# A change to a kernel

A Trainium2 kernel in Tile for eight cores. Each change is traced through the code before it is run; then its result is given, and at the end why.

## The inputs

From the reference program:

~~~python
D_MODEL = 1024
BATCH = 1
SEQ = 512
DEPTH = 2
DEC_BATCH = 1
DEC_SEQ = 512
PAST_LEN = 128
N_MIXERS = 2
N_RET_LAYERS = (DEPTH + 1) // 2
N_ATT_LAYERS = DEPTH // 2
GRID_W = 64
ROPE_THETA = 10000.0
EPS = 1e-6
RET_HEADS = 4
RET_DK = D_MODEL // RET_HEADS
RET_DV = 2 * D_MODEL // RET_HEADS
RET_CHUNK = 128
RET_IN = 2 * RET_HEADS * RET_DK + 2 * RET_HEADS * RET_DV
ATT_HD = 128
ATT_Q_HEADS = D_MODEL // ATT_HD
ATT_KV_HEADS = 2
ATT_GROUP = ATT_Q_HEADS // ATT_KV_HEADS
ATT_IN = (ATT_Q_HEADS + 2 * ATT_KV_HEADS) * ATT_HD
ATT_BLOCK = 128
D_FF = 4 * D_MODEL
kernel_name = 'hybrid_retention_gqa_adaln_encoder'
_drawn_inputs = setup_float32
def setup_float32(seed: int = 0) -> dict:
    key = jax.random.key(0)
    ks = jax.random.split(key, 18)
    f32 = jnp.float32
    def nrm(k, shape, fan_in):
        return jax.random.normal(k, shape, f32) * (fan_in ** -0.5)
    gam_f = 1.0 - 2.0 ** (-5.0 - np.arange(RET_HEADS))
    gam = np.stack([gam_f, gam_f[::-1]])
    base = jnp.asarray(np.log(gam / (1.0 - gam)), f32)
    ret_decay = base[None] + 0.1 * jax.random.normal(ks[9], (N_RET_LAYERS, 2, RET_HEADS), f32)
    return {
        'x_prompt': jax.random.normal(ks[0], (BATCH, SEQ, D_MODEL), f32),
        'x_sample': jax.random.normal(ks[1], (DEC_BATCH, DEC_SEQ, D_MODEL), f32),
        'c_prompt': jax.random.normal(ks[2], (BATCH, D_MODEL), f32),
        'c_sample': jax.random.normal(ks[3], (DEC_BATCH, D_MODEL), f32),
        'mod_w': nrm(ks[4], (DEPTH, D_MODEL, 6 * D_MODEL), D_MODEL),
        'mod_b': 0.02 * jax.random.normal(ks[5], (DEPTH, 6 * D_MODEL), f32),
        'norm1_g': 1.0 + 0.05 * jax.random.normal(ks[6], (DEPTH, D_MODEL), f32),
        'norm2_g': 1.0 + 0.05 * jax.random.normal(ks[7], (DEPTH, D_MODEL), f32),
        'ret_w_in': nrm(ks[8], (N_RET_LAYERS, D_MODEL, RET_IN), D_MODEL),
        'ret_decay': ret_decay,
        'ret_w_out': nrm(ks[10], (N_RET_LAYERS, RET_HEADS * RET_DV, D_MODEL), RET_HEADS * RET_DV),
        'att_w_in': nrm(ks[11], (N_ATT_LAYERS, D_MODEL, ATT_IN), D_MODEL),
        'att_q_gain': 1.0 + 0.05 * jax.random.normal(ks[12], (N_ATT_LAYERS, ATT_HD), f32),
        'att_k_gain': 1.0 + 0.05 * jax.random.normal(ks[13], (N_ATT_LAYERS, ATT_HD), f32),
        'att_w_out': nrm(ks[14], (N_ATT_LAYERS, ATT_Q_HEADS * ATT_HD, D_MODEL), ATT_Q_HEADS * ATT_HD),
        'mlp_w1': nrm(ks[15], (DEPTH, D_MODEL, D_FF), D_MODEL),
        'mlp_w2': nrm(ks[16], (DEPTH, D_FF, D_MODEL), D_FF),
        'final_g': 1.0 + 0.05 * jax.random.normal(ks[17], (D_MODEL,), f32),
    }
def setup_float32(seed=0):
    import zlib
    import numpy as np
    out = dict(_drawn_inputs(seed))
    spreads = {}
    factors = {'att_q_gain': 8.0, 'att_k_gain': 8.0}
    for name, (base, spread) in spreads.items():
        noise = np.random.default_rng([zlib.crc32(name.encode()), seed]).standard_normal(out[name].shape)
        drawn = base * np.exp(spread * noise) if base else spread * noise
        out[name] = __import__('jax').numpy.asarray(drawn.astype(out[name].dtype))
    for name, factor in factors.items():
        out[name] = (out[name] * factor).astype(out[name].dtype)
    return out
def setup_inputs():
    return {k: jnp.asarray(v).astype(jnp.bfloat16) for k, v in setup_float32(0).items()}
~~~

## The kernel

This version passes the check below. Parts that the changes do not touch are left out, as marked.

~~~python
import math
from contextlib import ExitStack
import ml_dtypes
import numpy as np
from concourse import bass, mybir
from concourse.libnrt import PhysicalAddress, get_dma_mask_from_physical, logical_to_physical_core_id
BF = mybir.dt.bfloat16
F32 = mybir.dt.float32
AF = mybir.ActivationFunctionType
ALU = mybir.AluOpType
AX = mybir.AxisListType
RSQ = AF.Abs_reciprocal_sqrt
POOL = mybir.EngineType.Pool
P = 128
D = 1024
EPS = 1e-6
NSLOT = 10
DEPTH = 4
PACE = 1900
LN16 = math.log(16.0)
def input_shard_spec():
    every = ("core_a", "core_b", "hbm")
    return {
        "x_prompt": (None, "core_b", None),
        "x_sample": (None, "core_b", None),
        "c_prompt": (None, every),
        "c_sample": (None, every),
        "mod_w": (None, every, None),
        "ret_w_out": (None, "hbm", None),
        "att_w_out": (None, "hbm", None),
        "mlp_w1": (None, None, "hbm"),
    }
# ... lines 33 to 76 left out
def kernel(tc, ins, outs):
    nc = tc.nc
    V, S, T, G = nc.vector, nc.scalar, nc.tensor, nc.gpsimd
    def act(out, in_, func=AF.Identity, bias=0.0, scale=1.0, **kw):
        return S.activation(out, in_, func, bias=bias, scale=scale, **kw)
# ... lines 82 to 84 left out
    NB, NF = tb_np.shape[1], tf_np.shape[2]
    with ExitStack() as es:
# ... lines 87 to 89 left out
        tp = es.enter_context(tc.sbuf_pool(name="tp", bufs=2))
# ... lines 91 to 93 left out
        spin_ps = psD.tile([P, 512], F32, name="spin")
        zeros = cst.tile([P, P], BF, name="zeros")
        V.memset(zeros[:], 0.0)
        def spin(n):
            for _ in range(n):
                T.matmul(
                    spin_ps[:].rearrange("p (a b) -> p a b", a=4),
                    zeros[:],
                    zeros[:].unsqueeze(1).to_broadcast([P, 4, P]),
                    start=True,
                    stop=True,
                )
        def pa(dt=F32):
            return psA.tile([P, 512 if dt == F32 else 1024], dt, tag="a", name="a")
        def pb(dt=F32):
            return psB.tile([P, 512 if dt == F32 else 1024], dt, tag="b", name="b")
        def c_(shape, dt, name):
            return cst.tile(shape, dt, name=name)
# ... lines 112 to 122 left out
        sum_s = c_([P, 3], F32, "sum_s")
        ident = tb[:, 0:P]
        permR = tb[:, 2 * P : 3 * P]
        permA = tb[:, 3 * P : 4 * P]
        ones = tb[:, P : 2 * P]
        csm = c_([P, 2], BF, "csm")
        mwA = wp.tile([P, 2048], BF, tag="w", name="mwA")
        nc.sync.dma_start(out=mwA[:, 0:512], in_=ins["mod_w"][0][:, 0:512])
        S.dma_start(out=csm[:, 0:1], in_=ins["c_prompt"].ap().rearrange("o p -> p o"))
        G.dma_start(out=csm[:, 1:2], in_=ins["c_sample"].ap().rearrange("o p -> p o"))
# ... lines 133 to 153 left out
        xin = wp.tile([P, 2, D], BF, tag="w", name="xin")
# ... lines 155 to 159 left out
        G.dma_start(out=dec[:], in_=ins["ret_decay"][0:1].rearrange("o d h -> o (d h)").to_broadcast([P, 8]))
        G.dma_start(out=vrow[0:96], in_=ins["mod_b"].ap().rearrange("l (b p) -> (l b) p", p=P))
        G.dma_start(out=vrow[96:112], in_=ins["norm1_g"].ap().rearrange("l (b p) -> (l b) p", p=P))
        G.dma_start(out=vrow[112:128], in_=ins["norm2_g"].ap().rearrange("l (b p) -> (l b) p", p=P))
        order, chunks, pend = ["mwA", "xin"], {"mwA": {"done": False}, "xin": {"done": False}}, []
        state = {"next": 2, "cols": 0, "last": None, "loads": [], "hold": False}
        def chunk(name, shape, pieces):
            chunks[name] = {"shape": shape, "pieces": pieces, "tile": None, "done": False, "n": len(order)}
            order.append(name)
        def kpieces(src, kn, n=4):
            q = kn // n
            return [((slice(None), slice(i * q, (i + 1) * q)), src[:, i * q : (i + 1) * q]) for i in range(n)]
        def emit_piece(gate):
            if not pend:
                while state["next"] < len(order):
# ... lines 175 to 178 left out
                    c["tile"] = wp.tile(c["shape"], BF, tag="w", name=nm)
# ... lines 180 to 186 left out
            if gate is not None:
                tc.add_manual_dep(
# ... lines 189 to 191 left out
            if len(state["loads"]) >= depth:
                tc.add_manual_dep(
# ... lines 194 to 200 left out
        def need(nm):
            c = chunks[nm]
            while c["tile"] is None or any(p[0] == nm for p in pend):
                assert emit_piece(None), nm
            return c["tile"]
        def done(*nms):
            for nm in nms:
                chunks[nm]["done"] = True
        def mm(out, l, r, start, stop, n=P):
            i = T.matmul(out, l, r, start=start, stop=stop)
            state["cols"] += n
            state["last"] = i
            if state["cols"] >= PACE and not state["hold"]:
                state["cols"] -= PACE
                emit_piece(i)
            return i
        def hold(on):
            state["hold"] = on
            state["cols"] = min(state["cols"], 5 * PACE)
        def tr(out, in_):
            state["cols"] += P
            return T.transpose(out, in_, ident)
        win = ins["ret_w_in"][0].rearrange("(k p) n -> p k n", p=P)
        chunk("k", [P, 8, 512], kpieces(win[:, :, bass.ds(w * 512 + 1024, 512)], 8))
# ... lines 225 to 270 left out
        cc = es.enter_context(
            tc.collective(
                replica_groups=[list(range(8))],
                shared_outs=[rA[:], rB[:], rC[0][:], rC[1][:], st_r[:], kv_r[:], fin_r[:], sum_r[:]] + [rx[i][t][:] for i in range(2) for t in range(2)],
                sems=40,
            )
# ... lines 277 to 297 left out
        def arrive(h, ns=1800):
            cc.wait_inc(h[0], 16, acquire=[h[1]], expected_ns=ns)
# ... lines 300 to 326 left out
        V.tensor_scalar(csf[:], csf[:], 1.0, None, op0=ALU.add)
        V.reciprocal(csf[:], csf[:])
        V.tensor_tensor(csf[:], csf[:], csm[:], op=ALU.mult)
        V.tensor_copy(csil[:, :, 0], csf[:])
# ... lines 331 to 335 left out
        def mod_part(srcs, recv, n, nm):
            ps = pa()
            for b, src in enumerate(srcs):
                mm(ps[:, 4 * b : 4 * b + 4], src, csil4, True, True, n=64)
            mine = c_([P, 2 * n], F32, nm)
            def rest():
                V.tensor_reduce(mine[:], ps[:, 0 : 4 * n].rearrange("p (c h) -> p c h", h=2), axis=AX.X, op=ALU.add)
                return spread(recv, mine[:])
            return rest
        semA = mod_part([mwA[:, b * P : (b + 1) * P] for b in range(16)], rA, 16, "mineA")()
        done("mwA")
        def gated_by(ld, inst):
            tc.add_manual_dep(
                ld.ins, inst.ins.name, mybir.DependencyInfo(mybir.DependencyClass.Sync, mybir.DependencyReason.DATA), reason="pace"
            )
# ... lines 351 to 363 left out
        G.dma_start(out=vrow2[0:1], in_=ins["att_q_gain"].ap())
        G.dma_start(out=vrow2[1:2], in_=ins["att_k_gain"].ap())
        G.dma_start(out=vrow2[2:10], in_=ins["final_g"].ap().rearrange("(b p) -> b p", p=P))
# ... lines 367 to 369 left out
        pv = pb()
        T.matmul(pv[:, 0:P], vrow[:], ident, start=True, stop=True)
        V.tensor_copy(vec[:], pv[:, 0:P])
        junk = tp.tile([P, D], BF, tag="yn", name="junk")
# ... lines 374 to 378 left out
        def x_raw(tt, half, ps):
            for d in range(4):
                dd = half * 4 + d
                T.matmul(ps[:, d * P : (d + 1) * P], xin[:, tt, dd * P : (dd + 1) * P], ident, start=True, stop=True)
            return ps
        def x_evac(tt, half, ps, on_v):
            dst = x[:, half * 4 : half * 4 + 4, tt * P : (tt + 1) * P]
            src = ps[:].rearrange("p (d n) -> p d n", d=4)
            if on_v:
                V.tensor_copy(dst, src)
            else:
                act(dst, src, AF.Copy)
        def diag_rs(tt):
            dgr = tp.tile([P, P], BF, tag="dgr", name="dgr")
            V.tensor_scalar(dgr[:], ident, rstd0[:, tt : tt + 1], None, op0=ALU.mult)
            return dgr
        def x_scaled(tt, dgr):
            pss = [pa(), pa()]
            for d in range(8):
                o = (d // 2) * P
                T.matmul(pss[d % 2][:, o : o + P], xin[:, tt, d * P : (d + 1) * P], dgr[:], start=True, stop=True)
            return pss
# ... lines 401 to 405 left out
        mod = c_([P, 96], F32, "mod")
        def finish_mod(sem, recv, lo, n, ns, mid=None):
            cc.wait_inc(sem, 14, acquire=[recv[:]], expected_ns=ns)
            t1 = tp.tile([P, 96], F32, tag="modt", name="modt")
            V.tensor_reduce(t1[:, 0 : 2 * n], recv[:].rearrange("p r c -> p c r"), axis=AX.X, op=ALU.add)
            if mid:
                mid()
            tv = t1[:, 0 : 2 * n].rearrange("p (b s) -> p s b", s=2)
            t2 = tp.tile([P, 48], F32, tag="modu", name="modu")
            V.scalar_tensor_tensor(t2[:, 0:n], tv[:, 0], sel_ns, vec[:, lo : lo + n], op0=ALU.mult, op1=ALU.add)
            V.scalar_tensor_tensor(mod[:, lo : lo + n], tv[:, 1], sel_s, t2[:, 0:n], op0=ALU.mult, op1=ALU.add)
        gain = c_([P, 4, 8], F32, "gain")
        def mk_gain(i):
            layer, which = i // 2, i % 2
            b = layer * 48 + which * 24
            g0 = 96 + which * 16 + layer * 8
            V.scalar_tensor_tensor(
                gain[:, i], mod[:, b + 8 : b + 16], 1.0, vec[:, g0 : g0 + 8], op0=ALU.add, op1=ALU.mult
            )
        def shift(i):
            b = (i // 2) * 48 + (i % 2) * 24
            return mod[:, b : b + 8]
        def gate(i):
            b = (i // 2) * 48 + (i % 2) * 24 + 16
            return mod[:, b : b + 8]
        class Sums:
            def __init__(self, tt, o=None, pe=False, xb=None):
                self.tt, self.o, self.q, self.ps, self.sq, self.pe = tt, o, 0, None, [], pe
                self.sl = slice(tt * P, (tt + 1) * P)
                self.xb = xb
            def dst(self, ds):
                return x[:, ds, self.sl] if self.xb is None else self.xb[:, ds]
            def add(self):
                o, q = self.o, self.q
                self.q += 1
                if self.pe:
                    out_add(o, 1)
                else:
                    qs = slice(q * 2, q * 2 + 2)
                    arrive(o["h"][q])
                    V.tensor_tensor(self.dst(qs), x[:, qs, self.sl], rx[o["i"]][self.tt][:, qs], op=ALU.add)
            def square(self, q, eng=None):
                qs = slice(q * 2, q * 2 + 2)
                sq = tp.tile([P, 2, P], BF, tag="sq", name="sq", bufs=4)
                if eng is None:
                    act(sq[:], self.dst(qs), AF.Square)
                else:
                    eng.tensor_tensor(sq[:], x[:, qs, self.sl], x[:, qs, self.sl], op=ALU.mult)
                self.sq.append((q, sq))
            def last(self, d, sq):
                o, k = self.o, 6 + d
                arrive(o["h"][3][d])
                V.tensor_tensor(self.dst(k), x[:, k, self.sl], rx[o["i"]][self.tt][:, k], op=ALU.add)
                act(sq[:, d], self.dst(k), AF.Square)
            def pre(self, n=1, eng=None):
                for _ in range(n):
                    self.add()
                    self.square(self.q - 1, eng)
            def mms(self, col=False):
                if self.ps is None:
                    self.ps = pb()
                for q, sq in self.sq:
                    for d in range(2):
                        k = q * 2 + d
                        if col:
                            T.matmul(self.ps[:, 0:1], sq[:, d], oneD[:, 0:1], start=k == 0, stop=k == 7)
                        else:
                            T.matmul(self.ps[:, 0:P], oneD[:], sq[:, d], start=k == 0, stop=k == 7)
                self.sq = []
            def rs(self, col=False, fn=None):
                return (fn or rsqrt_of)(self.ps[:, 0 : 1 if col else P])
        def rsqrt_of(ps, scale=1.0, eps=None):
            n = ps.shape[-1]
            if n > 8:
                r = tp.tile([P, P], F32, tag="rs", name="rs")
            else:
                r = tp.tile([P, 8], F32, tag="rc", name="rc", bufs=4)
            act(r[:, 0:n], ps, RSQ, bias=(eps or eps_t)[:], scale=scale)
            return r[:, 0:n]
        def rsqrt_exp(ps, scale=1.0, eps=None):
            n = ps.shape[-1]
            r = tp.tile([P, P], F32, tag="rs", name="rs") if n > 8 else tp.tile([P, 8], F32, tag="rc", name="rc", bufs=4)
            act(r[:, 0:n], ps, AF.Ln, bias=(eps or eps_t)[:], scale=scale)
            act(r[:, 0:n], r[:, 0:n], AF.Exp, scale=-0.5)
            return r[:, 0:n]
        def norm_h_steps(i, tt, rs):
            sl = slice(tt * P, (tt + 1) * P)
            h = tp.tile([P, 8, P], BF, tag="h", name="h", bufs=3)
            def scale(q):
                t1 = tp.tile([P, 2, P], F32, tag="ht", name="ht", bufs=3)
                V.tensor_tensor(
                    t1[:], x[:, q * 2 : q * 2 + 2, sl], rs.unsqueeze(1).to_broadcast([P, 2, P]), op=ALU.mult
                )
                return t1
# ... lines 500 to 507 left out
        def norm_h(i, tt, rs, mid=None):
            for q, h in enumerate(norm_h_steps(i, tt, rs)):
                if mid and q in mid:
                    mid[q]()
            return h
        sent = [None, None]
        def out_begin(i, tt):
            sent_wait(tt)
            snd = tp.tile([P, 8, P], BF, tag="snd", name="snd")
            sent[tt] = o = {"snd": snd, "h": [], "i": i, "tt": tt, "ps": [], "mine": [], "n": 0}
            return o
        def sent_wait(tt):
            if sent[tt]:
                cc.wait_inc(out_local[tt], 16 * sent[tt]["n"], acquire_for_writing=[sent[tt]["snd"][:]], block_collective=True)
        def out_dma(o, bs):
            i, tt = o["i"], o["tt"]
            n = o["n"]
            o["n"] += 1
            return send(rx[i][tt][:, bs], o["snd"][:, bs], 1, out_sems[i % 2][tt][n], out_local[tt])
        def out_pair(o, p, fn, mid=None):
            ps = pa()
            for d in range(2):
                fn(ps[:, d * P : (d + 1) * P], p * 2 + d)
                if mid and d == 0:
                    mid()
            o["ps"].append((p, ps))
        def out_mine(o):
            i, tt = o["i"], o["tt"]
            sl = slice(tt * P, (tt + 1) * P)
            for p, ps in o["mine"]:
                for d in range(2):
                    k = p * 2 + d
                    V.scalar_tensor_tensor(
                        x[:, k, sl], ps[:, d * P : (d + 1) * P], gate(i)[:, k : k + 1], x[:, k, sl], op0=ALU.mult, op1=ALU.add
                    )
            o["mine"] = []
        def out_evac(o, add=True, n=4):
            i, tt, snd = o["i"], o["tt"], o["snd"]
            for p, ps in o["ps"][:n]:
                for d in range(2):
                    k = p * 2 + d
                    act(snd[:, k], ps[:, d * P : (d + 1) * P], AF.Copy, scale=gate(i)[:, k : k + 1])
                hs = slice(p * 2, p * 2 + 2)
                o["h"].append(out_dma(o, hs))
                o["mine"].append((p, ps))
                if add:
                    out_mine(o)
            o["ps"] = o["ps"][n:]
        def out_last(o, fn, k):
            i, tt, snd = o["i"], o["tt"], o["snd"]
            sl = slice(tt * P, (tt + 1) * P)
            ps = pa()
            fn(ps[:, 0:P], k)
            def evac():
                act(snd[:, k], ps[:, 0:P], AF.Copy, scale=gate(i)[:, k : k + 1])
                o["h"][3:] = [(o["h"][3] if len(o["h"]) > 3 else []) + [out_dma(o, k)]]
                V.scalar_tensor_tensor(x[:, k, sl], ps[:, 0:P], gate(i)[:, k : k + 1], x[:, k, sl], op0=ALU.mult, op1=ALU.add)
            return evac
        def out_send(o):
            i, tt, snd = o["i"], o["tt"], o["snd"]
            for p, ps in o["ps"]:
                hs = slice(p * 2, p * 2 + 2)
                act(snd[:, hs].rearrange("p a b -> p (a b)"), ps[:, 0 : 2 * P], AF.Copy)
                o["h"].append(out_dma(o, hs))
            o["ps"] = []
        def out_add(o, n):
            i, tt = o["i"], o["tt"]
            sl = slice(tt * P, (tt + 1) * P)
            for _ in range(n):
                p = o["added"] = o.get("added", -1) + 1
                ps = pa()
                hs = slice(p * 2, p * 2 + 2)
                T.matmul(ps[:, 0 : 2 * P], ident, o["snd"][:, hs].rearrange("p a b -> p (a b)"), start=True, stop=False)
                arrive(o["h"][p])
                T.matmul(
                    ps[:, 0 : 2 * P], ident, rx[i][tt][:, hs].rearrange("p a b -> p (a b)"), start=False, stop=True
                )
                for d in range(2):
# ... lines 586 to 589 left out
        def ksteps(ps, parts, fill=None, ks=range(8)):
            for k in ks:
                for m, (l, r) in enumerate(parts):
                    mm(ps[:, m * P : (m + 1) * P], l(k), r(k), k == 0 and m == 0, k == 7 and m == len(parts) - 1)
                if fill and k in fill:
                    fill[k]()
# ... lines 596 to 602 left out
        def h_first(tt, ks=range(8)):
            if 0 in ks:
                hr[tt] = tp.tile([P, 8, P], BF, tag="h", name="h", bufs=3)
            h = hr[tt]
            for k in ks:
                src = xsc[tt][k % 2][:, (k // 2) * P : (k // 2 + 1) * P]
                if k % 2 == 0:
                    V.tensor_scalar(h[:, k], src, gain[:, 0, k : k + 1], shift(0)[:, k : k + 1], op0=ALU.mult, op1=ALU.add)
                else:
                    act(h[:, k], src, bias=shift(0)[:, k : k + 1], scale=gain[:, 0, k : k + 1])
# ... lines 613 to 615 left out
        def k_tile(tt, ps=None, ks=range(8)):
            ps = ps or pa()
            ksteps(ps, [(lambda k, m=m: wk[:, k, m * P : (m + 1) * P], lambda k: hr[tt][:, k]) for m in range(4)], None, ks)
            return ps
        lgv = lg8[:].rearrange("p (d w h) -> p d w h", d=2, w=2)
        lg = rp.tile([P, 4], F32, name="lg")
        lk = rp.tile([P, 2], F32, name="lk")
        lq = rp.tile([P, 2], F32, name="lq")
        def select(out, a, b, sa, sb, nm, shape):
            t1 = rp.tile(shape, F32, name=nm + "a")
            t2 = rp.tile(shape, F32, name=nm + "b")
            G.tensor_scalar(t1[:], a, sa, None, op0=ALU.mult)
            G.tensor_scalar(t2[:], b, sb, None, op0=ALU.mult)
            G.tensor_tensor(out, t1[:], t2[:], op=ALU.add)
        rcs = rp.tile([P, 2, 256], F32, name="rcs")
        rsn = rp.tile([P, 2, 256], F32, name="rsn")
# ... lines 632 to 640 left out
        kT = rp.tile([P, 2, 2, 256], BF, name="kT")
        qT = rp.tile([P, 2, 2, 256], BF, name="qT")
        qx = rp.tile([P, 2, 2, 256], BF, name="qx")
        def hdn(ap):
            return ap.rearrange("p (h d n) -> p h d n", h=2, d=2)
        def raw_of(ps):
            raw = tp.tile([P, 512], BF, tag="raw", name="raw")
            act(raw[:], ps[:], AF.Copy)
            return raw
        def rope_perm0(raw):
            pr = pa()
            mm(pr[:], permR, raw[:], True, True, n=512)
            return pr
        def rope_cos(ps, tt):
            t1 = tp.tile([P, 512], F32, tag="t1", name="t1")
            V.tensor_tensor(
                hdn(t1[:]),
                hdn(ps[:]),
                rcs[:, :, tt * P : (tt + 1) * P].unsqueeze(1).to_broadcast([P, 2, 2, P]),
                op=ALU.mult,
            )
            return t1
        def rope_sin(t1, pr, tt, dst):
            t2 = tp.tile([P, 512], F32, tag="t2", name="t2")
            V.tensor_tensor(
                hdn(t2[:]),
                hdn(pr[:]),
                rsn[:, :, tt * P : (tt + 1) * P].unsqueeze(1).to_broadcast([P, 2, 2, P]),
                op=ALU.mult,
            )
            V.tensor_tensor(dst[:, :, :, tt * P : (tt + 1) * P], hdn(t1[:]), hdn(t2[:]), op=ALU.add)
# ... lines 672 to 683 left out
        kw = rp.tile([P, 2, 2], F32, name="kw")
        qw = rp.tile([P, 2, 256], F32, name="qw")
        D3 = rp.tile([P, 2, 384], F32, name="D3")
        v = rp.tile([P, 2, 1024], BF, name="v")
        vw = rp.tile([P, 2, 1024], BF, tag="vw", name="vw")
        def proj_tok(nm, lt):
            wt = need(nm)
            ps = pa()
            for k in range(8):
                mm(ps[:], hr[lt][:, k], wt[:, k], k == 0, k == 7, n=512)
            return ps
        def v_evac(ps, lt, hd):
            act(v[:, lt, hd * 512 : (hd + 1) * 512], ps[:], AF.Copy)
            V.tensor_scalar(vw[:, lt, hd * 512 : (hd + 1) * 512], ps[:], kw[:, hd, lt : lt + 1], None, op0=ALU.mult)
        def decay_exps(hd):
            act(qw[:, hd], tf[:, 144:400], AF.Exp, scale=lq[:, hd : hd + 1], bias=nl16[:])
            dt1 = rp.tile([P, 384], F32, tag="dt1", name="dt1")
            G.tensor_scalar(dt1[:], tb[:, 4 * P : 7 * P], lg[:, hd : hd + 1], None, op0=ALU.mult)
            dt2 = rp.tile([P, 384], F32, tag="dt2", name="dt2")
            G.tensor_scalar(dt2[:], tb[:, 7 * P : 10 * P], lg[:, 2 + hd : 3 + hd], None, op0=ALU.mult)
            G.tensor_tensor(dt2[:], dt1[:], dt2[:], op=ALU.add)
            return lambda: act(D3[:, hd], dt2[:], AF.Exp, bias=nl16[:])
# ... lines 706 to 734 left out
        ktok = rp.tile([P, 2, 2, 256], BF, name="ktok")
# ... lines 736 to 753 left out
        pv2 = pb()
        T.matmul(pv2[:, 0:P], vrow2[:], ident, start=True, stop=True)
        V.tensor_copy(vec2[:], pv2[:, 0:16])
        nc.sync.dma_start(out=tf[:, 400:912], in_=tfv[:, 400:912])
        st_s = rp.tile([P, 2, 2, 512], BF, name="st_s")
# ... lines 759 to 775 left out
        sg = rp.tile([P, 2, 1024], BF, tag="vw", name="sg")
        def g_proj(lt, hd):
            ps = proj_tok(f"g{hd}", lt)
            act(sg[:, lt, hd * 512 : (hd + 1) * 512], ps[:], AF.Silu)
        wq = need("q")
        def q_tile(tt):
            ps = pa()
            for m in range(4):
                for k in range(8):
                    mm(ps[:, m * P : (m + 1) * P], wq[:, k, m * P : (m + 1) * P], hr[tt][:, k], k == 0, k == 7)
            return ps
        ST = rp.tile([P, 2, 2, 2, P], BF, name="ST")
# ... lines 788 to 836 left out
        def ret_y(u):
            jt, hd = u // 2, u % 2
            if jt == 0:
                arrive(st_h[hd])
                yn[hd] = tp.tile([P, 1024], BF, tag="yn", name="yn")
            ps = yps[u] = pa()
            for lt in range(2):
                mm(ps[:], ST[:, jt, hd, 1 - lt], v[:, lt, hd * 512 : (hd + 1) * 512], lt == 0, False, n=512)
            for dk in range(2):
                mm(ps[:], qx[:, hd, dk, jt * P : (jt + 1) * P], st_r[:, hd, dk], False, dk == 1, n=512)
        def y_stats(u):
            bs = tp.tile([P, 6], F32, tag="bs", name="bs")
            V.bn_stats(bs[:], yps[u][:])
            mv = tp.tile([P, 2], F32, tag="mv", name="mv", bufs=4)
            V.bn_aggr(mv[:], bs[:])
            r = rsqrt_of(mv[:, 1:2])
            nb = tp.tile([P, 1], F32, tag="nm", name="ynb")
            V.tensor_scalar(nb[:], mv[:, 0:1], -1.0, r, op0=ALU.mult, op1=ALU.mult)
            y1 = tp.tile([P, 512], F32, tag="f", name="y1", bufs=4)
            act(y1[:], yps[u][:], bias=nb[:], scale=r)
            mvs[u] = y1
        def y_gate(u):
            jt, hd = u // 2, u % 2
            sl = slice(hd * 512, (hd + 1) * 512)
            V.tensor_tensor(yn[jt][:, sl], mvs[u][:], sg[:, jt, sl], op=ALU.mult)
        def ret_t(jt):
            pt = pb(BF)
            for e in range(8):
                tr(pt[:, e * P : (e + 1) * P], yn[jt][:, e * P : (e + 1) * P])
            yT[jt] = tp.tile([P, 8, P], BF, tag="yT", name="yT")
            yv = yT[jt][:].rearrange("p a b -> p (a b)")
            V.tensor_copy(yv, pt[:])
        def ret_out(o, p, mid=None):
            wt = need(f"wo{p // 2}")
            def fn(ps, d):
                for k in range(8):
                    mm(ps, wt[:, k, (d % 4) * P : (d % 4 + 1) * P], yT[o["tt"]][:, k], k == 0, k == 7)
            out_pair(o, p, fn, mid)
        semC = [None, None]
        def mod_c(j):
            wt = need(f"mwC{j}")
            semC[j] = mod_part([wt[:, b * P : (b + 1) * P] for b in range(24)], rC[j], 24, f"mineC{j}")()
            done(f"mwC{j}")
# ... lines 880 to 919 left out
        def o1_23():
            out_evac(o1, False)
            ret_out(o1, 2)
            out_evac(o1, False)
# ... lines 924 to 931 left out
        def mlp_up(layer, h, tt, mid=None):
            hid = tp.tile([P, 16, P], BF, tag="hid", name="hid")
            for j in range(4):
# ... lines 935 to 946 left out
                rl = tp.tile([P, 512], F32, tag="f", name="rl", bufs=4)
# ... lines 948 to 950 left out
        def w2_fn(layer, half, hid):
            wts = [need(f"w2{layer}{half}{kh}") for kh in range(2)]
            def fn(ps, d):
                for k in range(16):
                    mm(ps, wts[k // 8][:, k % 8, (d % 4) * P : (d % 4 + 1) * P], hid[:, k], k == 0, k == 15)
            return fn
        def mlp_down(layer, o, p, hid, mid=None):
            out_pair(o, p, w2_fn(layer, p // 2, hid), mid)
            if o["tt"] == 1 and p == 1:
                done(f"w2{layer}00", f"w2{layer}01")
        def mlp(layer, h0, s1, after, extra, tail):
            i = 2 * layer + 1
            rs = {}
            def mid():
                s1.mms()
                rs[1] = s1.rs()
# ... lines 967 to 991 left out
            s1.square(1)
            tail = tail(res)
            next(tail)
            fn = w2_fn(layer, 1, hid1)
            ev6 = out_last(b, fn, 6)
            ev6()
            ev7 = out_last(b, fn, 7)
            done(f"w2{layer}10", f"w2{layer}11")
            next(tail)
            s1.add()
            ev7()
            s1.square(2)
            next(tail)
            sq = tp.tile([P, 2, P], BF, tag="sq", name="sq", bufs=4)
            s1.last(0, sq)
            next(tail)
            s1.last(1, sq)
            s1.sq.append((3, sq))
            return s1, res
        def rest_of_mod():
            finish_mod(semC[0], rC[0], 48, 24, 2500)
            finish_mod(semC[1], rC[1], 72, 24, 2500)
            mk_gain(2)
            mk_gain(3)
        at = ExitStack()
        ap_ = at.enter_context(tc.sbuf_pool(name="ap", bufs=1))
        kv = ap_.tile([P, 2, 2, P], BF, name="kv")
        q4 = ap_.tile([P, 4, 256], BF, name="q4")
        def rope_t1(ps, n, tt, gcol):
            sl = slice(400 + tt * P, 400 + (tt + 1) * P)
            t1 = tp.tile([P, 512], F32, tag="t1", name="t1")
            V.scalar_tensor_tensor(
                t1[:, 0 : n * P].rearrange("p (a b) -> p a b", a=n),
                ps.rearrange("p (a b) -> p a b", a=n),
                vec2[:, gcol : gcol + 1],
                tf[:, sl].unsqueeze(1).to_broadcast([P, n, P]),
                op0=ALU.mult,
                op1=ALU.mult,
            )
            return t1
        def rope_perm(qg, n):
            pr = pa()
            T.matmul(pr[:, 0 : n * P], permA, qg[:, 0 : n * P], start=True, stop=True)
            return pr
        def rope_add(t1, t2, dst, a, b, eng=None):
            (eng or V).tensor_tensor(
                dst[:, a:b],
                t1[:, a * P : b * P].rearrange("p (a b) -> p a b", b=P),
                t2[:, a * P : b * P].rearrange("p (a b) -> p a b", b=P),
                op=ALU.add,
            )
        def rope_sin1(t2, pr, tt, a, b):
            sl2 = slice(656 + tt * P, 656 + (tt + 1) * P)
            V.tensor_tensor(
                t2[:, a * P : b * P].rearrange("p (a b) -> p a b", b=P),
                pr[:, a * P : b * P].rearrange("p (a b) -> p a b", b=P),
                tf[:, sl2].unsqueeze(1).to_broadcast([P, b - a, P]),
                op=ALU.mult,
            )
        def rope_t2(t1, pr, n, tt, dst, rs=None, eng=None):
            sl2 = slice(656 + tt * P, 656 + (tt + 1) * P)
            N = n * P
            t2 = tp.tile([P, 512], F32, tag="t2", name="t2")
            V.tensor_tensor(
                t2[:, 0:N].rearrange("p (a b) -> p a b", a=n),
                pr[:, 0:N].rearrange("p (a b) -> p a b", a=n),
                tf[:, sl2].unsqueeze(1).to_broadcast([P, n, P]),
                op=ALU.mult,
            )
            if dst is None:
                return t2
            if rs is None:
                rope_add(t1, t2, dst, 0, n, eng)
            else:
                V.tensor_tensor(t1[:, 0:N], t1[:, 0:N], t2[:, 0:N], op=ALU.add)
                V.tensor_tensor(dst, t1[:, 0:N], rs, op=ALU.mult)
        def head_sq(ps, n):
            sq = ap_.tile([P, 512], BF, tag="hq", name="hq", bufs=4)
            act(sq[:, 0 : n * P], ps, AF.Square)
            return sq
        def head_sums(sq, n):
            pss = pb()
            for m in range(n):
                T.matmul(pss[:, m : m + 1], sq[:, m * P : (m + 1) * P], oneH[:, 0:1], start=True, stop=True)
            return pss[:, 0:n]
        def k_sums(sq):
            pss = pb()
            T.matmul(pss[:, 0:P], oneH[:], sq[:, 0:P], start=True, stop=True)
            return pss[:, 0:P]
        kv_h = []
        def att_kv(h, tt, fill=None):
            wt = need("akv")
            ps = pa()
            ksteps(ps, [(lambda k: wt[:, k, 0], lambda k: h[:, k]), (lambda k: h[:, k], lambda k: wt[:, k, 1])], fill)
            return ps
        def kv_evac(ps, tt):
            r = scaled(ps[:, 0:P], 1, 1), head_sq(ps[:, 0:P], 1)
            act(kv[:, tt, 1], ps[:, P : 2 * P], AF.Copy)
            return r
        def att_q(h, fill, ps=None, ms=range(4)):
            wt = need("aq")
            ps = ps or pa()
            for m in ms:
                for k in range(8):
                    mm(ps[:, m * P : (m + 1) * P], wt[:, k, m * P : (m + 1) * P], h[:, k], k == 0, k == 7)
                if m in fill:
                    fill[m]()
            return ps
        def scaled(ps, n, gcol):
            qg = ap_.tile([P, 512], BF, tag="hq", name="hq", bufs=4)
            act(qg[:, 0 : n * P], ps, AF.Copy, scale=vec2[:, gcol : gcol + 1])
            return qg
        def rq_of(sq, fn=None):
            return (fn or rsqrt_of)(head_sums(sq, 4), float(P), epsP_t)
        st = {}
        def k_pe(tt):
            qg, sq = st["ka", tt]
            st["kp", tt] = rope_perm(qg, 1), k_sums(sq)
        def rope_t1g(qg, tt, n=4, eng=G):
            sl = slice(400 + tt * P, 400 + (tt + 1) * P)
            t1 = tp.tile([P, 512], F32, tag="t1", name="t1")
            eng.tensor_tensor(
                t1[:, 0 : n * P].rearrange("p (a b) -> p a b", a=n),
                qg[:, 0 : n * P].rearrange("p (a b) -> p a b", a=n),
                tf[:, sl].unsqueeze(1).to_broadcast([P, n, P]),
                op=ALU.mult,
            )
            return t1
        def kq_tail(h0):
            yield
            k0 = st["k0"] = att_kv(h0, 0)
            st["q0"] = att_q(h0, {}, None, range(2))
            yield
            st["ka", 0] = kv_evac(k0, 0)
            yield
            yield
        s1, h0 = mlp(0, h0, s1, lambda rs, ev: norm_h(2, 0, rs, {1: ev}), rest_of_mod, kq_tail)
        s1.mms()
        rs1 = s1.rs()
        k_pe(0)
        q0 = att_q(h0, {}, st["q0"], range(2, 4))
        t1k = rope_t1(st["k0"][:, 0:P], 1, 0, 1)
        rsk = rsqrt_of(st["kp", 0][1])
        h1 = norm_h(2, 1, rs1)
        rope_t2(t1k, st["kp", 0][0], 1, 0, kv[:, 0, 0], rsk)
        qg = scaled(q0[:], 4, 0)
        t1q0 = rope_t1g(qg, 0)
        kv_h.append(send(kv_r[:, 0], kv[:, 0], 2, local=kv_local))
        k1 = att_kv(h1, 1, {1: lambda: spin(1), 3: lambda: spin(1), 5: lambda: spin(1)})
        pq0 = rope_perm(qg, 4)
        st["ka", 1] = kv_evac(k1, 1)
        qs0 = head_sq(q0[:], 4)
        t1k = rope_t1g(st["ka", 1][0], 1, 1, V)
        t2q0 = ap_.tile([P, 512], F32, name="t2q0")
        rope_sin1(t2q0, pq0, 0, 0, 1)
        q1 = att_q(h1, {0: lambda: k_pe(1), 1: lambda: st.update(hs=head_sums(qs0, 4))})
        done("akv", "aq")
        rsk = rsqrt_of(st["kp", 1][1])
        rqs = [rsqrt_of(st["hs"], float(P), epsP_t)]
        S.preload_act_table_set("natural_log_exp_and_others")
        rope_t2(t1k, st["kp", 1][0], 1, 1, kv[:, 1, 0], rsk)
        kv_h.append(send(kv_r[:, 1], kv[:, 1], 2, local=kv_local))
        hold(False)
        rope_add(t1q0, t2q0, q4[:, :, 0:P], 0, 1)
        rope_sin1(t2q0, pq0, 0, 1, 4)
        rope_add(t1q0, t2q0, q4[:, :, 0:P], 1, 2)
        rope_add(t1q0, t2q0, q4[:, :, 0:P], 2, 4, G)
        qg1 = scaled(q1[:], 4, 0)
        t1q1 = rope_t1g(qg1, 1)
        pes = [None] * 8
        po = [None, None]
        oTs = [None, None]
        sps = [None] * 8
        pts = [None] * 8
        def att_s(u):
            jt, hd = u // 4, u % 4
            ps = sps[u] = pa()
            q_ = q4[:, hd, jt * P : (jt + 1) * P]
            for tt in range(2):
                mm(ps[:, tt * P : (tt + 1) * P], q_, kv[:, tt, 0], True, True)
            for tt in range(2):
                if u == 0:
                    arrive(kv_h[tt])
                mm(ps[:, 256 + tt * P : 256 + (tt + 1) * P], q_, kv_r[:, tt, 0], True, True)
        def att_max(u):
            nm = tp.tile([P, 1], F32, tag="nm", name="nm")
            V.tensor_reduce(nm[:], sps[u][:], axis=AX.X, op=ALU.max, negate=True)
            return nm
        def att_exp(u, nm):
            jt, hd = u // 4, u % 4
            pe = ap_.tile([P, 512], BF, tag="pe", name="pe", bufs=4)
            sm = tp.tile([P, 1], F32, tag="sm", name="sm", bufs=4)
            rq = rqs[jt][:, hd : hd + 1]
            nb = tp.tile([P, 1], F32, tag="nb", name="nb")
            V.tensor_tensor(nb[:], nm[:], rq, op=ALU.mult)
            act(pe[:], sps[u][:], AF.Exp, bias=nb[:], scale=rq, accum_out=sm[:])
            pes[u] = (pe, sm)
        dgs = [None] * 8
        def att_d(u):
            dgs[u] = ap_.tile([P, P], BF, tag="dgn", name="dgn", bufs=3)
            ri = tp.tile([P, 1], F32, tag="ri", name="ri")
            V.reciprocal(ri[:], pes[u][1][:])
            G.tensor_scalar(dgs[u][:], ident, ri[:], None, op0=ALU.mult)
        def att_n(u):
            pe = pes[u][0]
            pt = pts[u] = pb()
            for kt in range(4):
                mm(pt[:, kt * P : (kt + 1) * P], pe[:, kt * P : (kt + 1) * P], dgs[u][:], True, True)
        pTs = [None] * 8
        def att_c(u, on_v):
            pT = pTs[u] = ap_.tile([P, 512], BF, tag="pT", name="pT", bufs=2)
            if on_v:
                V.tensor_copy(pT[:], pts[u][:, 0:512])
            else:
                act(pT[:], pts[u][:, 0:512], AF.Copy)
        def att_v(u):
            jt, hd = u // 4, u % 4
            if hd == 0:
                po[jt] = pa()
            for kt in range(4):
                src = kv if kt < 2 else kv_r
                mm(po[jt][:, hd * P : (hd + 1) * P], src[:, kt % 2, 1], pTs[u][:, kt * P : (kt + 1) * P], kt == 0, kt == 3)
            if hd == 3:
                oTs[jt] = ap_.tile([P, 4, P], BF, tag="oT", name="oT", bufs=2)
                act(oTs[jt][:].rearrange("p a b -> p (a b)"), po[jt][:], AF.Copy)
        def att_out(o, p):
            wt = need("wao")
            def fn(ps, d):
                for k in range(4):
                    mm(ps, wt[:, k, d * P : (d + 1) * P], oTs[o["tt"]][:, k], k == 0, k == 3)
            out_pair(o, p, fn)
        o0, o1 = out_begin(2, 0), out_begin(2, 1)
        cc.wait_inc(kv_local, 32, acquire_for_writing=[kv[:]], block_collective=True)
        att_s(0)
        for u in range(8):
            v_copy = u - 3 in (1, 3, 4)
            if u >= 3 and not v_copy:
                att_c(u - 3, False)
            nm = att_max(u)
            att_exp(u, nm)
            if v_copy:
                att_c(u - 3, True)
            if u >= 1:
                att_d(u - 1)
            if u < 7:
                att_s(u + 1)
            if u == 0:
                pq1 = rope_perm(qg1, 4)
                qs1 = head_sq(q1[:], 4)
                spin(3)
            if u == 1:
                t2q1 = rope_t2(t1q1, pq1, 4, 1, None)
                rope_add(t1q1, t2q1, q4[:, :, P : 2 * P], 0, 1)
                rope_add(t1q1, t2q1, q4[:, :, P : 2 * P], 1, 4, G)
                rqs.append(rq_of(qs1, rsqrt_exp))
                spin(3)
            if u >= 2:
                att_n(u - 2)
            if u >= 3:
                att_v(u - 3)
            if u == 6:
                hold(True)
            if u == 7:
                att_out(o0, 0)
                att_out(o0, 1)
        s0, s1 = Sums(0, o0, True), Sums(1, o1)
        att_d(7)
        att_n(6)
        att_c(5, True)
        out_send(o0)
        att_n(7)
        att_v(5)
        att_out(o0, 2)
        att_out(o0, 3)
        att_c(6, False)
        out_send(o0)
        att_c(7, True)
        att_v(6)
        s0.pre(2, G)
        att_v(7)
        s0.pre(2)
        att_out(o1, 0)
        att_out(o1, 1)
        s0.mms()
        rs0 = s0.rs(False, rsqrt_exp)
        att_out(o1, 2)
        out_evac(o1, False, 1)
        att_out(o1, 3)
        done("wao")
        hold(False)
        h0 = norm_h(3, 0, rs0, {3: lambda: out_evac(o1, False)})
        out_mine(o1)
        at.close()
        dg = tp.tile([P, 8, P], BF, tag="yT", name="dg")
        def flat(t):
            return t[:].rearrange("p a b -> p (a b)")
        rx00, rx01 = flat(rx[0][0]), flat(rx[0][1])
        slots = [
            [flat(rC[0]).bitcast(BF)[:, 0:512]]
            + [flat(rB).bitcast(BF)[:, j * 512 : (j + 1) * 512] for j in range(2)]
            + [rx01[:, j * 512 : (j + 1) * 512] for j in range(2)]
            + [flat(rA).bitcast(BF), kv_r[:].rearrange("p a b c -> p (a b c)")],
            [flat(rC[1]).bitcast(BF)[:, 0:512]]
            + [rx00[:, j * 512 : (j + 1) * 512] for j in range(2)]
            + [fin_r[:, j] for j in range(4)],
        ]
        free = next(sem_it)
        freed = []
        gate_o = tp.tile([P, 8], F32, tag="rc", name="gate_o", bufs=4)
        fing_o = tp.tile([P, 8], F32, tag="rc", name="fing_o", bufs=4)
        def own(out, src, tmp, lo, n):
            V.tensor_scalar(tmp, src[:, lo : lo + n], sel_nw, None, op0=ALU.mult)
            V.scalar_tensor_tensor(out, src[:, lo + n : lo + 2 * n], sel_w, tmp, op0=ALU.mult, op1=ALU.add)
        def release():
            i = cc.remote_sem_update_broadcast(
                free, release=[rA[:], rB[:], rC[0][:], rC[1][:], kv_r[:], fin_r[:], rx[0][0][:], rx[0][1][:]]
            )
            freed.append(i.ins.remote_sem_inc())
            own(fing_o[:, 0:4], vec2, fing_o[:, 4:8], 2, 4)
            own(gate_o[:, 0:4], gate(3), gate_o[:, 4:8], 0, 4)
            for d in range(4):
                G.tensor_scalar(dg[:, d], ident, fing_o[:, d : d + 1], None, op0=ALU.mult)
        def hid_r(tt, k, n=1):
            if tt == 0:
                return st_r[:].rearrange("p a b (c n) -> p (a b c) n", n=P)[:, k : k + n]
            return rx[1][k // 8][:, k % 8 : k % 8 + n]
        hid_h = [[], []]
        def hid_send(tt, hid, j):
            dst = hid_r(tt, j * 4, 4)
            hid_h[tt].append(send(dst, hid[:, j * 4 : j * 4 + 4], 1, out_sems[1][tt][j], out_local[tt]))
        xo = [None, None]
        groups = ((0, 0, P), (1, 0, 64), (1, 64, 64))
        xb = [None] * 3
        def own_x(tt):
            xo[tt] = tp.tile([P, 512], F32, tag=f"t{tt + 1}", name="xo")
            tmp = tp.tile([P, 512], F32, tag="f", name="xt", bufs=4)
            own(
                xo[tt][:].rearrange("p (a b) -> p a b", b=P),
                x[:, :, tt * P : (tt + 1) * P],
                tmp[:].rearrange("p (a b) -> p a b", b=P),
                0,
                4,
            )
        def down(g, hid, d, mid=None):
            tt, t0, n = groups[g]
            ts = slice(t0, t0 + n)
            if d == 0:
                xb[g] = tp.tile([P, 8, P], BF, tag="h", name="xb", bufs=3)
                if n < P:
                    V.memset(xb[g][:, :, n:], 0.0)
            wts = [need(f"w21{h}{kh}") for h in range(2) for kh in range(2)]
            ps = pa()
            for k in range(32):
                if g < 2 and d == 0 and k >= 16 and k % 4 == 0:
                    arrive(hid_h[tt][(k - 16) // 4])
                r = hid[:, k, ts] if k < 16 else hid_r(tt, k - 16)[:, 0, ts]
                mm(ps[:, 0:n], wts[k // 8][:, k % 8, d * P : (d + 1) * P], r, k == 0, k == 31, n=n)
                if mid and k in mid:
                    mid[k]()
            V.scalar_tensor_tensor(
                xb[g][:, d, 0:n],
                ps[:, 0:n],
                gate_o[:, d : d + 1],
                xo[tt][:, d * P + t0 : d * P + t0 + n],
                op0=ALU.mult,
                op1=ALU.add,
            )
            act(xb[g][:, 4 + d, 0:n], xb[g][:, d, 0:n], AF.Square)
        fin = [{}, {}, {}]
        def fin_mm(g, d):
            f = fin[g]
            if d == 0:
                a = pa()
                f["pts"] = [a[:, 0:256], pa()[:, 0:256] if g else a[:, 256:512]]
                f["ss"] = pb()
            T.matmul(f["ss"][:, 0:1], xb[g][:, 4 + d], oneD[:, 0:1], start=d == 0, stop=d == 3)
            T.matmul(
                f["pts"][d // 2][:, (d % 2) * P : (d % 2 + 1) * P], xb[g][:, d], dg[:, d], start=True, stop=True
            )
        sum_sems = out_sems[0][0][0:3]
        sum_local = fin_local = kv_local
        def fin_sum(g):
            n = groups[g][2]
            V.tensor_scalar(sum_s[0:n, g : g + 1], fin[g]["ss"][0:n, 0:1], EPS, None, op0=ALU.add)
            fin[g]["h"] = send(sum_r[0:n, g : g + 1], sum_s[0:n, g : g + 1], 1, sum_sems[g], sum_local)
        fin_sems = [[next(sem_it) for _ in range(3 if g else 1)] for g in range(3)]
        ys01 = tp.tile([P, D], BF, tag="yn", name="ys01")
        ys2 = tp.tile([P, D], BF, tag="yn", name="ys2")
        fin_src = [ys01[:, 0:512], ys01[0:64, 512:1024], ys2[0:64, 0:512]]
        def slot(g, r):
            tt, t0, n = groups[g]
            return slots[tt][r - 1][t0 : t0 + n]
        def fin_out(g):
            tt, t0, n = groups[g]
            arrive(fin[g]["h"])
            rt_ = tp.tile([P, 8], F32, tag="rc", name="rc", bufs=4)
            act(rt_[0:n, 0:1], fin[g]["ss"][0:n, 0:1], RSQ, bias=sum_r[0:n, g : g + 1])
            pts, ys = fin[g]["pts"], fin_src[g]
            act(ys[:, 0:256], pts[0][0:n], AF.Copy, scale=rt_[0:n, 0:1])
            V.tensor_scalar(ys[:, 256:512], pts[1][0:n], rt_[0:n, 0:1], None, op0=ALU.mult)
            if g == 0:
                cc.wait_inc(free, freed[0], block_collective=True)
            for arm in tc.SwitchCoreId([POOL], n=128):
# ... lines 1395 to 1419 left out
        def fin_arrive(g, arm):
            for sem, js in zip(fin_sems[g], ((1,), (2, 3), (4, 5, 6, 7)) if g else (tuple(range(1, 8)),)):
                n = sum(
                    bin(
                        get_dma_mask_from_physical(
                            logical_to_physical_core_id(arm.logical + j, 0, trn_type="TRN2"), arm.pa.phys
                        )
                    ).count("1")
                    for j in js
                )
                cc.wait_inc(sem, n, acquire=[slot(g, j) for j in js])
# ... lines 1431 to 1453 left out
        def mid():
            s1.mms()
            rs[1] = s1.rs(False, rsqrt_exp)
# ... lines 1457 to 1494 left out
        cc.wait_inc(out_local[0], 64, acquire_for_writing=[hid0[:]], block_collective=True)
        cc.wait_inc(out_local[1], 64, acquire_for_writing=[hid1[:]], block_collective=True)
# ... lines 1497 to 1499 left out
~~~

## The check

Each version is built for the chip and then run in the instruction-level simulator with its race detector on. The run must end, and the outputs must be finite and agree with the reference within bounds. A version can fail by a data race, a semaphore race, a deadlock, NaN or inf, wrong values, a read of memory that it has not written, or a refusal by the build. The simulator fills memory that was never written with NaN and refuses most reads of bytes that still belong to an earlier tile. Tile gives a tile its slot at its first write; tiles of one tag take their slots in the order in which the code first writes them, while other ready work may be reordered; a deadlock over slots is found when the kernel is built.

## Change 1, to the kernel above

~~~diff
--- before.py
+++ after.py
@@ -1189,9 +1189,7 @@
         dgs = [None] * 8
         def att_d(u):
             dgs[u] = ap_.tile([P, P], BF, tag="dgn", name="dgn", bufs=3)
-            ri = tp.tile([P, 1], F32, tag="ri", name="ri")
-            V.reciprocal(ri[:], pes[u][1][:])
-            G.tensor_scalar(dgs[u][:], ident, ri[:], None, op0=ALU.mult)
+            G.tensor_scalar(dgs[u][:], ident, pes[u][1][:], None, op0=ALU.divide)
         def att_n(u):
             pe = pes[u][0]
             pt = pts[u] = pb()
~~~

### Trace

1. There is one hunk, in `att_d`. Removed: the `ri` tile ([P, 1] F32, pool `tp`, tag `ri`, two slots of 4 bytes a partition) and `V.reciprocal(ri[:], pes[u][1][:])`. Altered: `G.tensor_scalar(dgs[u][:], ident, ri[:], None, op0=ALU.mult)` becomes a `tensor_scalar` on the same engine with `pes[u][1][:]`, the `sm` tile, as scalar and `ALU.divide` as operation. Output `dgs[u]` (tag `dgn`, `bufs=3`, BF, [P, P]) and input `ident` are unchanged. No PSUM bank, collective semaphore or matmul is touched.

2. Who writes the new operand? `sm = tp.tile([P, 1], F32, tag="sm", name="sm", bufs=4)` is allocated in `att_exp` and filled by `accum_out=sm[:]` of the Exp ACTIVATE; `pes[u] = (pe, sm)` makes `pes[u][1]` that tile. In the loop, trip u=0 runs `att_exp(0)`, and trip 1 runs `att_exp(1)` and then `att_d(0)`. A middle trip, u=4, runs `att_exp(4)` and then `att_d(3)`. The last is `att_exp(7)` in trip 7, with `att_d(7)` after the loop. Every read follows its write, under the same name, over all 128 partitions.

3. Ordering: the removed reciprocal carried a wait of Vector on Scalar, and the mult carried a wait of GpSimd on Vector. Is GpSimd now left without a wait on Scalar? The read `pes[u][1][:]` is an access to a tracked tile, so Tile generates the Scalar-to-GpSimd semaphore itself. `sm` is an SBUF tile, so the wait is an ordinary read-after-write edge on the ACTIVATE that makes the accumulator output.

4. Reuse of `sm`: four slots over eight units. `sm` of unit 4 takes unit 0's slot. That first write comes in `att_exp(4)`, while the last read of unit 0 is `att_d(0)` in trip 1. For unit 7 the slot is unit 3's, read by `att_d(3)` in trip 4. The releasing reader is now GpSimd in place of Vector. Could that form a cycle? `att_exp(4)` would wait for the GpSimd op of `att_d(0)`, which needs only `sm` 0 and a `dgn` slot. The slot for `dgs[3]` waits on `att_n(0)`, issued in trip 2, before `att_d(3)` in trip 4. Each wait points backward in the printed order, so no cycle appears.

5. GpSimd neighbours: trip 1 has `rope_add(t1q1, t2q1, q4[:, :, P : 2 * P], 1, 4, G)` after `att_d(0)`, and the tail has `s0.pre(2, G)` after `att_d(7)`. `att_d` writes all of `dgs[u]`; none of these reads it. `dgs[u]` goes to TensorE in `att_n`, behind a generated wait. `ident` and `sm` both live in SBUF and the output is SBUF, so the rule that GpSimd cannot touch PSUM is kept.

6. Values: the direction of the division is the question. The stream is `ident` and the scalar is `sm`, so `tensor_scalar` with `op0` gives in0 op scalar: ident / sm. On the diagonal that is 1/sm, off it 0/sm. The old result was ident times 1/sm. Can `sm` be zero? The bias is the negated row maximum times `rq`, and the scale is the same `rq`, which is positive; the largest exponent is about 0, so each sum is at least about 1 and at most about 512. Hence 0/sm is 0, no NaN arises, and the diagonal differs only by rounding before the bf16 output.

7. Legality: a [P, 1] fp32 scalar from SBUF is the form that `ri` had. Shapes [128, 128] in and out are the same. Is `divide` accepted by GpSimd's `tensor_scalar`? The Trainium skill names an iterative divide for the Vector engine and describes GpSimd as programmable cores running loops in software; it does not list GpSimd's ALU operations. No printed line refuses the operation, and no other GpSimd line uses it, so this stays a residual risk and not a finding.

8. Removing tag `ri` frees 8 bytes a partition before padding; no printed line other than `att_d` uses that tag. Space can only shrink, and Vector loses eight small instructions without losing a producer that anyone else reads.

9. Forecast: no ordering, reuse or value fault follows. The riskiest new access is GpSimd's read of `sm`, closed by the tracked tile written through `accum_out=sm[:]`; the remaining doubt is a refusal of divide on that engine. The version is expected to pass.

Verdict before the run: it passes the check (chance of passing: 72 in 100).

### Result

The version was refused by the build.

~~~text
AssertionError: tensor_scalar on nc.gpsimd: op0=divide and op1=bypass must each be one of bypass, add, subtract, mult, max, min, is_equal, is_gt, is_ge, is_le, is_lt, the Pool engine's TENSOR_SCALAR op set (neuron-cc: NCC_IXCG966 "Instruction engine check failed (Pool)"; a bit-vector op pair is a Vector-engine-only form there, NCC_IBIR766). not_equal and the bit-vector ops run on nc.vector.tensor_scalar; divide, pow, mod and abs_max on neither engine's tensor_scalar
~~~

## Why change 1 failed

Another version passed the same check. Against the failing version:

~~~diff
--- before.py
+++ after.py
@@ -1189,7 +1189,9 @@
         dgs = [None] * 8
         def att_d(u):
             dgs[u] = ap_.tile([P, P], BF, tag="dgn", name="dgn", bufs=3)
-            G.tensor_scalar(dgs[u][:], ident, pes[u][1][:], None, op0=ALU.divide)
+            ri = tp.tile([P, 1], F32, tag="ri", name="ri")
+            V.reciprocal(ri[:], pes[u][1][:])
+            V.tensor_scalar(dgs[u][:], ident, ri[:], None, op0=ALU.mult)
         def att_n(u):
             pe = pes[u][0]
             pt = pts[u] = pb()
~~~

The changed line is `G.tensor_scalar(dgs[u][:], ident, pes[u][1][:], None, op0=ALU.divide)`. The message states the rule that decides the case: on `nc.gpsimd`, both operations of a `tensor_scalar` must come from bypass, add, subtract, mult, max, min and five comparisons it lists (`is_equal` to `is_lt`, without `not_equal`). `divide` is not among them, so the builder asserts when `att_d` is first traced. The second operation, not given in the call, appears in the message as bypass, which is allowed; `divide` alone is at fault.

The message adds that `divide` runs on neither engine's `tensor_scalar`, so moving the same line to `V` would not have helped.

The repair restores `V.reciprocal(ri[:], pes[u][1][:])` and multiplies with `op0=ALU.mult`. That removes the illegal operation and so cures the fault; it does not merely silence the check. It also puts the multiply on `V` where the original kernel had `G`. The message does not require that move, since mult is in the Pool set and `G.tensor_scalar(..., op0=ALU.mult)` stands in the passing kernel. What protected that kernel was the split into a Vector reciprocal and a multiply.

On a chip. The build refuses this version, so no program exists and nothing reaches a chip.

The trace in hindsight. Step 7 went wrong. It asked "Is `divide` accepted by GpSimd's `tensor_scalar`?", found no support, and closed with "a residual risk and not a finding". It leaned on the Vector engine's iterative divide and on GpSimd being programmable, neither of which shows that this instruction accepts `divide` there. It also took the absence of a refusing line as a reason to go on. Step 9 carried the error on: it ranked GpSimd's read of `sm` above the doubt about `divide` and forecast a pass.

The printed code gave a strong hint: every printed `G.tensor_scalar` uses `op0=ALU.mult`, and, reciprocal square roots on the Scalar engine apart, every printed division is built from `V.reciprocal` and a multiplication, as in `V.reciprocal(csf[:], csf[:])` followed by `op=ALU.mult`. `ALU.divide` appears nowhere else. That is a hint and not proof, but it should have weighed against the pass more than it did.

Steps 2 to 6 on order, reuse and values meet no contradiction in the result, which stops before any run; they remain not run for this version.

To carry over. When a change brings an ALU operation that the kernel uses nowhere else, check that the named instruction on that engine supports it, and do not infer support from the engine being programmable or from another engine's datapath. For `tensor_scalar` the message rules out `divide` on both GpSimd and Vector.
